# A change to a kernel

A Trainium2 kernel in Tile. Each change is traced through the code before it is run; then its result is given, and at the end why.

## The inputs

From the reference program:

~~~python
D_MODEL = 1024
BATCH = 1
SEQ = 256
DEPTH = 1
MEM_LEN = 256
CONV_W = 512
CONV_WIDTH = 3
ATT_HEADS = 8
ATT_DH = 64
ATT_W = ATT_HEADS * ATT_DH
MOBA_BLOCK = 256
MOBA_TOPK = 3
Q_CHUNK = 16
MEM_HEADS = 4
MEM_DH = 128
MEM_W = MEM_HEADS * MEM_DH
NUM_BUCKETS = 32
MAX_EXACT = NUM_BUCKETS // 2
MAX_DISTANCE = 1024
D_FF = 2816
FFN_CONV_WIDTH = 3
N_BRANCHES = 3
RMS_EPS = 1e-6
NEG = -1e30
IN_SPLITS = [CONV_W, CONV_W, CONV_W, ATT_W, ATT_W, ATT_W, MEM_W, D_MODEL, D_MODEL, D_MODEL]
IN_COLS = sum(IN_SPLITS)
IN_OFFSETS = list(np.cumsum(IN_SPLITS)[:-1])
kernel_name = "hybrid_conv_moba_mem_gated_block"
_drawn_inputs = setup_inputs
def setup_inputs(seed: int = 0) -> dict:
    key = jax.random.key(seed)
    ks = jax.random.split(key, 20)
    def nrm(k, shape, scale):
        return jax.random.normal(k, shape, jnp.float32) * scale
    def gain(k):
        return 1.0 + nrm(k, (DEPTH, D_MODEL), 0.05)
    return {
        "x": nrm(ks[0], (BATCH, SEQ, D_MODEL), 1.0),
        "mem": nrm(ks[1], (BATCH, MEM_LEN, D_MODEL), 1.0),
        "rel_bias": nrm(ks[2], (NUM_BUCKETS, ATT_HEADS), 0.5),
        "g_pre_mix": gain(ks[3]),
        "g_post_mix": gain(ks[4]),
        "g_pre_ffn": gain(ks[5]),
        "g_post_ffn": gain(ks[6]),
        "g_mem": gain(ks[7]),
        "w_in": nrm(ks[8], (DEPTH, D_MODEL, IN_COLS), D_MODEL ** -0.5),
        "b_gate": nrm(ks[9], (DEPTH, N_BRANCHES * D_MODEL), 0.01),
        "conv_mix_w": nrm(ks[10], (DEPTH, CONV_WIDTH, CONV_W), CONV_WIDTH ** -0.5),
        "w_conv_out": nrm(ks[11], (DEPTH, CONV_W, D_MODEL), CONV_W ** -0.5),
        "w_attn_out": nrm(ks[12], (DEPTH, ATT_W, D_MODEL), ATT_W ** -0.5),
        "w_mem_kv": nrm(ks[13], (DEPTH, D_MODEL, 2 * MEM_W), D_MODEL ** -0.5),
        "w_mem_out": nrm(ks[14], (DEPTH, MEM_W, D_MODEL), MEM_W ** -0.5),
        "w_out": nrm(ks[15], (DEPTH, D_MODEL, D_MODEL), D_MODEL ** -0.5),
        "w_up": nrm(ks[16], (DEPTH, D_MODEL, 2 * D_FF), D_MODEL ** -0.5),
        "ffn_conv_w": nrm(ks[17], (DEPTH, FFN_CONV_WIDTH, 2 * D_FF), FFN_CONV_WIDTH ** -0.5),
        "ffn_conv_b": nrm(ks[18], (DEPTH, 2 * D_FF), 0.01),
        "w_down": nrm(ks[19], (DEPTH, D_FF, D_MODEL), D_FF ** -0.5),
    }
def setup_inputs(seed=0):
    import zlib
    import numpy as np
    out = dict(_drawn_inputs(seed))
    spreads = {}
    factors = {'g_mem': 8.0, 'b_gate': 8.0, 'ffn_conv_b': 6.877, 'rel_bias': 4.922}
    for name, (base, spread) in spreads.items():
        noise = np.random.default_rng([zlib.crc32(name.encode()), seed]).standard_normal(out[name].shape)
        drawn = base * np.exp(spread * noise) if base else spread * noise
        out[name] = __import__('jax').numpy.asarray(drawn.astype(out[name].dtype))
    for name, factor in factors.items():
        out[name] = (out[name] * factor).astype(out[name].dtype)
    return out
~~~

## The kernel

This version passes the check below. Lines that stand in the diff are not repeated here, as marked.

~~~python
import math
from contextlib import ExitStack
import numpy as np
import concourse.bass as bass
import concourse.tile as tile
from concourse import mybir
from concourse._compat import with_exitstack
# ... lines 8 to 13 stand in the diff
PSUM = bass.MemoryType.PSUM
P = 128
D = 1024
S = 256
KT = D // P
NT = S // P
H = 8
DH = 64
HM = 4
CW = 512
DFF = 2816
NFB = DFF // P
NB = 32
# ... lines 27 to 32 stand in the diff
    nf = np.maximum(n, NB // 2).astype(np.float32)
    large = NB // 2 + (np.log(nf / np.float32(NB // 2)) / np.float32(math.log(1024 / (NB // 2)))
                       * np.float32(NB - NB // 2)).astype(np.int32)
    bucket = np.where(n < NB // 2, n, np.minimum(large, NB - 1))
    table = np.zeros((NB + 1, TOEP), np.float32)
    table[bucket, np.arange(TOEP)] = 1.0
    table[:, dist < 0] = 0.0
    table[NB, dist < 0] = NEG
    return table
@with_exitstack
def trunk(ctx, tc, x, mem, rel_bias, g_pre_mix, g_post_mix, g_pre_ffn, g_post_ffn, g_mem, w_in, b_gate,
          conv_mix_w, w_conv_out, w_attn_out, w_mem_kv, w_mem_out, w_out, w_up, ffn_conv_w, ffn_conv_b,
          w_down, buckets, out):
    nc = tc.nc
    const = ctx.enter_context(tc.tile_pool(name="const", bufs=1))
    sb = ctx.enter_context(tc.tile_pool(name="sb", bufs=1))
    wp = ctx.enter_context(tc.tile_pool(name="wp", bufs=1))
    wk = ctx.enter_context(tc.tile_pool(name="wk", bufs=2))
    ps = ctx.enter_context(tc.tile_pool(name="ps", bufs=4, space=PSUM))
    dr = ctx.enter_context(tc.tile_pool(name="dr", bufs=1, space=bass.MemoryType.DRAM))
    def f32(ap):
        return ap.bitcast(F32)
    def bank(name="mm"):
# ... lines 56 to 208 stand in the diff
    nc.vector.tensor_copy(brow, pb[:H, :TOEP])
    bd = dr.tile([H, P, TOEP], F32, name="bd")
    nc.gpsimd.dma_start(bd, brow[:, None, :].broadcast_to([H, P, TOEP]))
# ... lines 212 to 310 stand in the diff
                    nc.scalar.activation(sg[:, i * S:(i + 1) * S], p[:, i * S:(i + 1) * S], AF.Tanh, scale=0.5,
# ... lines 312 to 376 stand in the diff
            fs.append(up(c))
        if c == 0:
# ... lines 379 to 402 stand in the diff
          "ffn_conv_b", "w_down")
def kernel(**inputs):
    import concourse.bacc as bacc
    from concourse.bass_utils import run_bass_kernel_spmd
    nc = bacc.Bacc("TRN2", target_bir_lowering=False, num_devices=1)
    arrays, args = {}, []
    for name in _NAMES + ("buckets",):
        if name == "buckets":
            a = rel_bucket_table()
        else:
            a = np.asarray(inputs[name])
            if name not in _FLAT and name != "rel_bias":
                a = a[0]
        a = np.ascontiguousarray(a)
        arrays[f"in_{name}_dram"] = a
        args.append(nc.dram_tensor(f"in_{name}_dram", a.shape, mybir.dt.from_np(a.dtype), kind="ExternalInput").ap())
    out = nc.dram_tensor("out_0_dram", (S, D), F32, kind="ExternalOutput").ap()
    with tile.TileContext(nc) as tc:
        trunk(tc, *args, out)
    r = run_bass_kernel_spmd(nc, [arrays], core_ids=[0])
    return r.results[0]["out_0_dram"].reshape(1, S, D)
~~~

## The check

Each version is built for the chip and then run in the instruction-level simulator with its race detector on. The run must end, and the outputs must be finite and agree with the reference within bounds. A version can fail by a data race, a semaphore race, a deadlock, NaN or inf, wrong values, a read of memory that it has not written, or a refusal by the build. The simulator fills memory that was never written with NaN and refuses most reads of bytes that still belong to an earlier tile. Tile gives a tile its slot at its first write; tiles of one tag take their slots in the order in which the code first writes them, while other ready work may be reordered; a deadlock over slots is found when the kernel is built. The race detector takes semaphore waits and drains, with what follows from them, as order. Queue order serves between TensorE's matmuls and transposes, except in the row-tile case below; on another engine it does not order a compute instruction's write after an earlier compute instruction's read, whatever the distance. It also counts as data races, when nothing orders them, two engines on one PSUM bank and 32-partition quadrant, reads included; two matmuls from different row tiles of one tiling mode into one bank and quadrant; and two Pool instructions in which different Q7 cores both read or both write the same 16 partitions, the cores being counted from each operand's start partition. A wait on an engine's compute instruction covers its earlier compute instructions. Most reads of SBUF or PSUM bytes last written under another tensor's name are refused, padding included.

## Change 1, to the kernel above

~~~diff
--- before.py
+++ after.py
@@ -8,6 +8,7 @@
 from concourse.masks import make_identity
 F32 = mybir.dt.float32
 F32R = mybir.dt.float32r
+BF16 = mybir.dt.bfloat16
 AF = mybir.ActivationFunctionType
 ALU = mybir.AluOpType
 AX = mybir.AxisListType
@@ -27,6 +28,8 @@
 NEG = -1e30
 EPS = 1e-6
 TOEP = 384
+WARM = 14
+YB = 6
 def rel_bucket_table():
     dist = 255 - np.arange(TOEP)
     n = np.maximum(dist, 0)
@@ -56,153 +59,240 @@
         return ps.tile([P, 512], F32, tag="mm", name=name, bufs=4)
     def acc(name):
         return ps.tile([P, D], F32, tag="acc", name=name, bufs=2)
-    xs, mems = [], []
     x_sb = sb.tile([P, NT, D], F32, tag="x", name="x_sb")
     m_sb = sb.tile([P, NT, D], F32, tag="E", name="m_sb")
-    for t in range(NT):
-        nc.sync.dma_start(m_sb[:, t], mem[t * P:(t + 1) * P, :])
-    rows = const.tile([64, P], F32, name="rows")
+    def load_tokens(dst, src, c):
+        nc.sync.dma_start(dst[:, :, c:c + 512], src[:, c:c + 512].rearrange("(t p) c -> p t c", p=P))
+    load_tokens(m_sb, mem, 0)
+    misc = sb.tile([P, 1024], F32, tag="z", name="misc")
+    rows, rows2, bk = misc[:64, :P], misc[:, P:3 * P].rearrange("p (a b) -> p a b", b=P), misc[:NB + 1, 512:512 + TOEP]
     r0 = 0
-    for name, src, n in (("gm", g_mem, 8), ("gp", g_pre_mix, 8), ("gf", g_pre_ffn, 8), ("bg", b_gate, 24),
-                         ("cw", conv_mix_w, 12)):
+    for src, n in ((g_mem, 8), (g_pre_mix, 8), (g_pre_ffn, 8), (b_gate, 24), (conv_mix_w, 12)):
         nc.scalar.dma_start(rows[r0:r0 + n, :], src.rearrange("a (n p) -> (a n) p", p=P))
         r0 += n
-    for t in range(NT):
-        nc.scalar.dma_start(x_sb[:, t], x[t * P:(t + 1) * P, :])
-    rows2 = const.tile([P, 2, P], F32, name="rows2")
     nc.gpsimd.dma_start(rows2[:88, 0], ffn_conv_w[0:2, :].rearrange("a (n p) -> (a n) p", p=P))
     nc.gpsimd.dma_start(rows2[:44, 1], ffn_conv_w[2:3, :].rearrange("a (n p) -> (a n) p", p=P))
     nc.gpsimd.dma_start(rows2[44:88, 1], ffn_conv_b.rearrange("a (n p) -> (a n) p", p=P))
     rb = const.tile([NB + 1, H], F32, name="rb")
+    warm = wk.tile([P, 512], BF16, tag="junk", name="warm", bufs=1)
+    ident = const.tile([P, P], F32, name="ident")
+    ones = const.tile([P, P], F32, name="ones")
+    mhalf = const.tile([P, 1], F32, name="mhalf")
+    nc.vector.memset(warm, 0.0)
+    nc.vector.memset(ones, 1.0)
+    nc.vector.memset(mhalf, -0.5)
     nc.vector.memset(rb, 1.0)
+    make_identity(nc, ident)
     nc.gpsimd.dma_start(rb[:NB], rel_bias)
-    bk = const.tile([NB + 1, TOEP], F32, name="bk")
     nc.gpsimd.dma_start(bk, buckets)
-    ident = const.tile([P, P], F32, name="ident")
-    make_identity(nc, ident)
-    mhalf = const.tile([P, 1], F32, name="mhalf")
-    nc.vector.memset(mhalf, -0.5)
-    def load(view, shape):
-        raw = wp.tile([P, 2048], F32, tag="raw", name="raw", bufs=4)
-        v = raw[:, :shape[0] * shape[1]].rearrange("p (a b) -> p a b", b=shape[1])
-        nc.sync.dma_start(v, view)
-        return v
-    def split(v, kt, n):
-        hi = wp.tile([P, 1024], F32R, tag="wh", name="wh", bufs=5).rearrange("p (a b) -> p a b", b=n)
-        lo = wp.tile([P, 1024], F32R, tag="wl", name="wl", bufs=5).rearrange("p (a b) -> p a b", b=n)
-        nc.scalar.activation(hi, v, AF.Copy)
-        nc.vector.tensor_tensor(lo, v, f32(hi), ALU.subtract)
-        return hi, lo
-    def cols(w, c0, n, kt=KT):
-        per = min(2048 // kt, n)
-        for c in range(c0, c0 + n, per):
-            v = load(w[:, c:c + per].rearrange("(k p) c -> p k c", p=P), (kt, per))
-            for b in range(0, per, 1024 // kt):
-                hi, lo = split(v[:, :, b:b + 1024 // kt], kt, 1024 // kt)
-                for j in range(0, 1024 // kt, P):
-                    yield hi[:, :, j:j + P], lo[:, :, j:j + P]
-    def ktiles(w, c0, n):
+    NCH = DFF // 256
+    grans, pieces = [], []
+    def plan_cols(w, c0, n):
         kt = w.shape[0] // P
-        per = 2048 // n
-        for k in range(0, kt, per):
-            v = load(w[k * P:(k + per) * P, c0:c0 + n].rearrange("(k p) c -> p k c", p=P), (per, n))
-            for b in range(0, per, 1024 // n):
-                hi, lo = split(v[:, b:b + 1024 // n], 1024 // n, n)
-                for j in range(1024 // n):
-                    yield hi[:, j], lo[:, j]
-    def mm_cols(dst, wh, wl, ah, al, kt=KT):
+        step = 1024 // kt
+        for c in range(c0, c0 + n, 256):
+            m = min(256, n)
+            grans.append((w[:, c:c + m].rearrange("(k p) c -> p k c", p=P), kt, m))
+            for b in range(0, m, step):
+                pieces.append((len(grans) - 1, slice(0, kt), slice(b, b + step)))
+    def plan_ktiles(w, c0, n, per=None):
+        per = per or 2048 // n
+        step = 1024 // n
+        for k in range(0, w.shape[0] // P, per):
+            grans.append((w[k * P:(k + per) * P, c0:c0 + n].rearrange("(k p) c -> p k c", p=P), per, n))
+            for b in range(0, per, step):
+                pieces.append((len(grans) - 1, slice(b, b + step), slice(0, n)))
+    plan_ktiles(w_mem_kv, 512, 512, 2)
+    plan_cols(w_mem_kv, 0, 512)
+    plan_ktiles(w_in, 2560, 512)
+    for c0 in (1536, 2048, 3072, 512, 1024, 0):
+        plan_cols(w_in, c0, 512)
+    for q in range(4):
+        for n, w in enumerate((w_conv_out, w_attn_out, w_mem_out)):
+            plan_cols(w_in, 3584 + n * D + q * 256, 256)
+            plan_cols(w, q * 256, 256)
+    plan_ktiles(w_out, 0, D)
+    downs = []
+    for c in range(NCH + 1):
+        if c < NCH:
+            plan_cols(w_up, DFF + c * 256, 256)
+            plan_cols(w_up, c * 256, 256)
+        if c:
+            plan_ktiles(w_down[(c - 1) * 256:c * 256], 0, D)
+    RAWS, PARTS, AHEAD = 3, 5, 3
+    raws, parts = [], []
+    used, freed = 0, 0
+    def load_until(n):
+        while len(raws) < min(n, len(grans)):
+            view, a, b = grans[len(raws)]
+            raw = wp.tile([P, 2048], F32, tag="raw", name="raw", bufs=RAWS)
+            v = raw[:, :a * b].rearrange("p (a b) -> p a b", b=b)
+            nc.sync.dma_start(v, view)
+            raws.append(v)
+    def split_until(n):
+        while len(parts) < min(n, len(pieces), freed + PARTS):
+            g, ra, rb_ = pieces[len(parts)]
+            load_until(g + RAWS)
+            v = raws[g][:, ra, rb_]
+            n_ = v.shape[2]
+            hi = wp.tile([P, 1024], F32R, tag="wh", name="wh", bufs=PARTS).rearrange("p (a b) -> p a b", b=n_)
+            lo = wp.tile([P, 1024], F32R, tag="wl", name="wl", bufs=PARTS).rearrange("p (a b) -> p a b", b=n_)
+            nc.scalar.activation(hi, v, AF.Copy)
+            nc.vector.tensor_tensor(lo, v, f32(hi), ALU.subtract)
+            parts.append((hi, lo))
+    def weights(hold=False):
+        nonlocal used, freed
+        if not hold:
+            freed = used
+        split_until(used + 1 + AHEAD)
+        used += 1
+        return parts[used - 1]
+    def mm_cols(dst, wh, wl, ah, al):
+        kt = wh.shape[1]
         for k in range(kt):
             nc.tensor.matmul(dst, wh[:, k], ah[:, k], start=(k == 0), stop=False)
             nc.tensor.matmul(dst, wh[:, k], al[:, k], start=False, stop=False)
             nc.tensor.matmul(dst, wl[:, k], ah[:, k], start=False, stop=(k == kt - 1))
     def mm_ktile(dsts, wh, wl, ah, al, first, last):
-        n = len(dsts)
-        for i, d in enumerate(dsts):
-            nc.tensor.matmul(d, ah, wh[:, i * 512:(i + 1) * 512], start=first, stop=False)
-        for i, d in enumerate(dsts):
-            nc.tensor.matmul(d, ah, wl[:, i * 512:(i + 1) * 512], start=False, stop=False)
-        for i, d in enumerate(dsts):
-            nc.tensor.matmul(d, al, wh[:, i * 512:(i + 1) * 512], start=False, stop=last)
+        for a, w in ((ah, wh), (ah, wl), (al, wh)):
+            for d, c in dsts:
+                nc.tensor.matmul(d, a, w[:, c:c + 512], start=(first and w is wh and a is ah),
+                                 stop=(last and a is al))
+    def mm3(dst, a, b, first=True, last=True):
+        for n, (i, j) in enumerate(((0, 0), (0, 1), (1, 0))):
+            nc.tensor.matmul(dst, a[i], b[j], start=(first and n == 0), stop=(last and n == 2))
     def hilo(hi, lo, src, scale=1.0):
         nc.scalar.activation(hi, src, AF.Copy, scale=scale)
         if isinstance(scale, float) and scale == 1.0:
             nc.vector.tensor_tensor(lo, src, f32(hi), ALU.subtract)
         else:
             nc.vector.scalar_tensor_tensor(lo, src, scale, f32(hi), op0=ALU.mult, op1=ALU.subtract)
-    def rstd_of(src, name):
-        junk = wk.tile([P, D], F32, tag="pT", name="junk")
-        ss = wk.tile([P, 1], F32, tag="ss", name="ss", bufs=4)
-        nc.scalar.activation(junk, src, AF.Square, accum_out=ss)
-        ms = wk.tile([P, 1], F32, tag="ms", name="ms", bufs=4)
-        nc.vector.tensor_scalar(ms, ss, 1.0 / D, EPS, op0=ALU.mult, op1=ALU.add)
-        r = wk.tile([P, 1], F32, tag="r", name=name, bufs=4)
+    def small(name, n=1):
+        return wk.tile([P, n], F32, tag=f"small{n}", name=name, bufs=8)
+    def square(src, ss):
+        junk = wk.tile([P, 512], F32, tag="junk", name="junk", bufs=1)
+        nc.scalar.activation(junk[:, :src.shape[-1]], src, AF.Square, scale=D ** -0.5, accum_out=ss)
+    def rstd_of(parts_, name):
+        ms = small("ms")
+        if len(parts_) == 2:
+            nc.vector.tensor_scalar(ms, parts_[0], parts_[1], EPS, op0=ALU.add, op1=ALU.add)
+        else:
+            nc.vector.tensor_scalar(ms, parts_[0], EPS, None, op0=ALU.add)
+        r = small(name)
         nc.gpsimd.tensor_tensor(r, ms, mhalf, op=ALU.pow)
         return r
+    def rstd_full(src, name):
+        ss = small("ss", 2)
+        for i in range(2):
+            square(src[:, i * 512:(i + 1) * 512], ss[:, i:i + 1])
+        return rstd_of([ss[:, 0:1], ss[:, 1:2]], name)
+    def spread(rs, name):
+        dg = wk.tile([P, NT, P], F32, tag="dg", name="dg", bufs=1)
+        for t in range(NT):
+            nc.vector.tensor_scalar_mul(dg[:, t], ident, rs[t])
+        p = bank("sp")
+        for t in range(NT):
+            nc.tensor.matmul(p[:, t * P:(t + 1) * P], ones, dg[:, t], start=True, stop=True)
+        r = const.tile([P, S], F32, name=name)
+        nc.vector.tensor_copy(r, p[:, :S])
+        return r
+    def two(p):
+        return p.rearrange("p (b s) -> p b s", s=S)
+    def twice(r):
+        return r[:, None, :].broadcast_to([P, 2, S])
+    def tok(t):
+        return slice(t * P, (t + 1) * P)
+    def transpose_pair(dst, src, g, k):
+        p = bank("tp")
+        for kk in range(2):
+            for t in range(NT):
+                nc.tensor.transpose(p[:, kk * S + t * P:kk * S + (t + 1) * P],
+                                    src[:, t, (k + kk) * P:(k + kk + 1) * P], ident)
+        for kk in range(2):
+            hilo(dst[:, 0, k + kk], dst[:, 1, k + kk], p[:, kk * S:(kk + 1) * S], g[:, k + kk:k + kk + 1])
+    def blocks(nb, a, evac):
+        p, wh, wl = None, None, None
+        for b in range(nb):
+            if wh is None:
+                wh, wl = weights()
+                at = 0
+            if b % 2 == 0:
+                p = bank("ft")
+            mm_cols(p[:, (b % 2) * S:(b % 2 + 1) * S], wh[:, :, at:at + P], wl[:, :, at:at + P], a[:, 0], a[:, 1])
+            at += P
+            if at == wh.shape[2]:
+                wh = None
+            if b % 2:
+                evac(b - 1, p)
+            yield
+    def run(gen):
+        for _ in gen:
+            pass
+    def to_parts(dst, scale=1.0):
+        return lambda b, p: hilo(dst[:, 0, b:b + 2], dst[:, 1, b:b + 2], two(p), scale)
+    load_until(1)
+    load_tokens(m_sb, mem, 512)
+    load_until(2)
+    pw = bank("pw")
+    for _ in range(WARM):
+        nc.tensor.matmul(pw, warm[:, :P], warm, start=True, stop=True)
+    par = const.tile([P, 60], F32, name="par")
     pt = bank("pt")
     nc.tensor.transpose(pt[:, :60], rows[:60, :], ident[:60, :60])
-    par = const.tile([P, 60], F32, name="par")
     nc.vector.tensor_copy(par, pt[:, :60])
     gm, gp, gf, bg, cw = par[:, 0:8], par[:, 8:16], par[:, 16:24], par[:, 24:48], par[:, 48:60]
     bgh = const.tile([P, 24], F32, name="bgh")
+    memT = sb.tile([P, 2, KT, S], F32R, tag="A", name="memT")
+    mv = sb.tile([P, 2, NT, CW], F32R, tag="E", name="mv")
+    pv = acc("pmv")
+    for k in range(0, KT, 2):
+        transpose_pair(memT, m_sb, gm, k)
+        wh, wl = weights()
+        for j in range(2):
+            for t in range(NT):
+                mm_ktile([(pv[:, t * 512:(t + 1) * 512], 0)], wh[:, j], wl[:, j], memT[:, 0, k + j, tok(t)],
+                         memT[:, 1, k + j, tok(t)], k + j == 0, k + j == KT - 1)
+        if k == 2:
+            load_tokens(x_sb, x, 0)
+            load_tokens(x_sb, x, 512)
+    rm = [rstd_full(m_sb[:, t], "rm") for t in range(NT)]
     nc.vector.tensor_scalar_mul(bgh, bg, 0.5)
-    fw = const.tile([P, 2, 4 * NFB], F32, name="fw")
-    for i in range(2):
-        pt = bank("pt")
-        nc.tensor.transpose(pt[:, :88], rows2[:88, i], ident[:88, :88])
-        nc.vector.tensor_copy(fw[:, i], pt[:, :88])
-    def transposed(src, g, tag, name):
-        dst = sb.tile([P, 2, KT, S], F32R, tag=tag, name=name)
-        for k in range(0, KT, 2):
-            p = bank("tp")
-            for kk in range(2):
-                for t in range(NT):
-                    nc.tensor.transpose(p[:, kk * S + t * P:kk * S + (t + 1) * P],
-                                        src[t][:, (k + kk) * P:(k + kk + 1) * P], ident)
-            for kk in range(2):
-                hilo(dst[:, 0, k + kk], dst[:, 1, k + kk], p[:, kk * S:(kk + 1) * S], g[:, k + kk:k + kk + 1])
-        return dst[:, 0], dst[:, 1]
-    def normed(dst, src, name):
-        for t in range(NT):
-            nc.vector.tensor_scalar_mul(dst[:, t], src[:, t], rstd_of(src[:, t], f"{name}{t}"))
-        return [dst[:, t] for t in range(NT)]
-    mh, ml = transposed(normed(m_sb, m_sb, "rm"), gm, "A", "memT")
-    mv = sb.tile([P, 2, NT, CW], F32R, tag="E", name="mv")
-    pv = [bank("pmv0"), bank("pmv1")]
-    for k, (wh, wl) in enumerate(ktiles(w_mem_kv, 512, 512)):
-        for t in range(NT):
-            mm_ktile([pv[t]], wh, wl, mh[:, k, t * P:(t + 1) * P], ml[:, k, t * P:(t + 1) * P], k == 0, k == KT - 1)
     for t in range(NT):
-        hilo(mv[:, 0, t], mv[:, 1, t], pv[t])
-    def features(w, c0, nb, ah, al, kt, evac):
-        p = None
-        for b, (wh, wl) in enumerate(cols(w, c0, nb * P, kt)):
-            if b % 2 == 0:
-                p = bank("ft")
-            mm_cols(p[:, (b % 2) * S:(b % 2 + 1) * S], wh, wl, ah, al, kt)
-            if b % 2:
-                evac(b - 1, p)
-    def to_parts(dst, scale=1.0):
-        def evac(b, p):
-            hilo(dst[:, 0, b:b + 2], dst[:, 1, b:b + 2], p.rearrange("p (b s) -> p b s", s=S), scale)
-        return evac
+        hilo(mv[:, 0, t], mv[:, 1, t], pv[:, t * 512:(t + 1) * 512], rm[t])
+    rms = spread(rm, "rms")
     mk = sb.tile([P, 2, HM, S], F32R, tag="mk", name="mk")
-    features(w_mem_kv, 0, 4, mh, ml, KT, to_parts(mk))
+    def mk_evac(b, p):
+        y = wk.tile([P, 2, S], F32, tag="y", name="y", bufs=YB)
+        nc.vector.tensor_tensor(y, two(p), twice(rms), ALU.mult)
+        hilo(mk[:, 0, b:b + 2], mk[:, 1, b:b + 2], y)
+    gen = blocks(4, memT, mk_evac)
+    next(gen)
     xn = sb.tile([P, NT, D], F32, tag="G", name="xn")
-    hh, hl = transposed(normed(xn, x_sb, "rx"), gp, "B", "hT")
+    for t in range(NT):
+        nc.vector.tensor_scalar_mul(xn[:, t], x_sb[:, t], rstd_full(x_sb[:, t], "rx"))
+    next(gen)
+    hT = sb.tile([P, 2, KT, S], F32R, tag="B", name="hT")
+    for k in range(0, KT, 4):
+        for kk in range(k, k + 4, 2):
+            transpose_pair(hT, xn, gp, kk)
+        next(gen, None)
+    run(gen)
     vp = sb.tile([P, 2, NT, H, P], F32R, tag="A", name="vp")
     nc.gpsimd.memset(f32(vp), 0.0)
-    pv = [bank("pv0"), bank("pv1")]
-    for k, (wh, wl) in enumerate(ktiles(w_in, 2560, 512)):
-        for t in range(NT):
-            mm_ktile([pv[t]], wh, wl, hh[:, k, t * P:(t + 1) * P], hl[:, k, t * P:(t + 1) * P], k == 0, k == KT - 1)
+    pv = acc("pv")
+    for k in range(0, KT, 2):
+        wh, wl = weights()
+        for j in range(2):
+            for t in range(NT):
+                mm_ktile([(pv[:, t * 512:(t + 1) * 512], 0)], wh[:, j], wl[:, j], hT[:, 0, k + j, tok(t)],
+                         hT[:, 1, k + j, tok(t)], k + j == 0, k + j == KT - 1)
     for t in range(NT):
         for j in range(2):
-            src = pv[t].rearrange("p (h j d) -> p h j d", j=2, d=DH)[:, :, j]
+            src = pv[:, t * 512:(t + 1) * 512].rearrange("p (h j d) -> p h j d", j=2, d=DH)[:, :, j]
             hilo(vp[:, 0, t, j::2, j * DH:(j + 1) * DH], vp[:, 1, t, j::2, j * DH:(j + 1) * DH], src)
     qk = sb.tile([P, 2, 2, 4, S], F32R, tag="C", name="qk")
     qT, kT = qk[:, 0], qk[:, 1]
-    features(w_in, 1536, 4, hh, hl, KT, to_parts(qT, DH ** -0.5))
-    features(w_in, 2048, 4, hh, hl, KT, to_parts(kT))
+    run(blocks(4, hT, to_parts(qT, DH ** -0.5)))
     pb = bank("pb")
     nc.tensor.matmul(pb[:H, :TOEP], rb, bk, start=True, stop=True)
     brow = wk.tile([H, TOEP], F32, tag="e", name="brow", bufs=3)
@@ -212,99 +302,95 @@
     bias = sb.tile([P, H, S], F32, tag="bias", name="bias")
     nc.gpsimd.dma_start(bias, bass.AP(tensor=bd.tensor, offset=bd.offset + 127,
                                       ap=[[TOEP - 1, P], [P * TOEP, H], [1, S]]))
+    run(blocks(4, hT, to_parts(kT)))
+    fw = const.tile([P, 2, 4 * NFB], F32, name="fw")
+    for i in range(2):
+        pt = bank("pt")
+        nc.tensor.transpose(pt[:, :88], rows2[:88, i], ident[:88, :88])
+        nc.vector.tensor_copy(fw[:, i], pt[:, :88])
+    qm = sb.tile([P, 2, HM, S], F32R, tag="qm", name="qm")
     oT = sb.tile([P, 2, 4, S], F32R, tag="G", name="oT")
-    def softmax_rows(e, src, n, mx, scale):
-        neg = wk.tile([P, 1], F32, tag="neg", name="neg", bufs=4)
+    omT = sb.tile([P, 2, HM, S], F32R, tag="bias", name="omT")
+    pos = [None]
+    def softmax_tail(e, segs, mx, src, scale):
+        neg = small("neg", 2)
         nc.vector.tensor_scalar_mul(neg, mx, -scale)
-        sm = wk.tile([P, 1], F32, tag="sm", name="sm", bufs=4)
-        nc.scalar.activation(e, src, AF.Exp, bias=neg, scale=scale, accum_out=sm)
-        rc = wk.tile([P, 1], F32, tag="rc", name="rc", bufs=4)
+        sm = small("sm", 2)
+        for i, c in enumerate(segs):
+            nc.scalar.activation(e[:, c], src[:, c], AF.Exp, bias=neg[:, i:i + 1], scale=scale, accum_out=sm[:, i:i + 1])
+        rc = small("rc", 2)
         nc.vector.reciprocal(rc, sm)
-        nc.vector.tensor_scalar_mul(e, e, rc)
-    def attend(pair):
-        po = bank("po")
-        for j in range(2):
-            h = 2 * pair + j
-            r = slice(j * DH, (j + 1) * DH)
-            sc = bank("sc")
-            for i, (c0, n) in enumerate(((0, P), (P, S))):
-                qs = [qT[r, a, pair, i * P:(i + 1) * P] for a in range(2)]
-                ks = [kT[r, a, pair, :n] for a in range(2)]
-                nc.tensor.matmul(sc[:, c0:c0 + n], qs[0], ks[0], start=True, stop=False)
-                nc.tensor.matmul(sc[:, c0:c0 + n], qs[0], ks[1], start=False, stop=False)
-                nc.tensor.matmul(sc[:, c0:c0 + n], qs[1], ks[0], start=False, stop=True)
-            e = wk.tile([P, TOEP], F32, tag="e", name="e", bufs=3)
-            for i, (c0, n) in enumerate(((0, P), (P, S))):
-                mx = wk.tile([P, 1], F32, tag="mx", name="mx", bufs=4)
-                es = e[:, c0:c0 + n]
-                nc.vector.tensor_tensor_reduce(es, sc[:, c0:c0 + n], bias[:, h, S - n:], 1.0, -3e38, ALU.add, ALU.max, mx)
-                softmax_rows(es, es, n, mx, 1.0)
-            pp = bank("pp")
-            for i, (src, dst) in enumerate(((0, 0), (P, P), (2 * P, 2 * P))):
-                nc.tensor.transpose(pp[:, dst:dst + P], e[:, src:src + P], ident)
-            pT = wk.tile([P, 2, TOEP], F32R, tag="pT", name="pT", bufs=2)
-            hilo(pT[:, 0], pT[:, 1], pp[:, :TOEP])
-            vh = [[vp[:, a, t, h, :] for t in range(NT)] for a in range(2)]
-            for n, (a, b) in enumerate(((0, 0), (0, 1), (1, 0))):
-                nc.tensor.matmul(po[:, :S], vh[a][0], pT[:, b, :S], start=(j == 0 and n == 0), stop=False)
-            for n, (a, b) in enumerate(((0, 0), (0, 1), (1, 0))):
-                nc.tensor.matmul(po[:, P:S], vh[a][1], pT[:, b, S:], start=False, stop=(j == 1 and n == 2))
-        hilo(oT[:, 0, pair], oT[:, 1, pair], po[:, :S])
-    for pair in range(4):
-        attend(pair)
-    qm = sb.tile([P, 2, HM, S], F32R, tag="qm", name="qm")
-    features(w_in, 3072, 4, hh, hl, KT, to_parts(qm))
-    omT = sb.tile([P, 2, HM, S], F32R, tag="bias", name="omT")
+        for i, c in enumerate(segs):
+            nc.vector.tensor_scalar_mul(e[:, c], e[:, c], rc[:, i:i + 1])
+    def attend(h):
+        pair, r = h // 2, slice((h % 2) * DH, (h % 2 + 1) * DH)
+        A = acc("at")
+        sc, pp = A[:, :512], A[:, 512:]
+        segs = (slice(0, P), slice(P, TOEP))
+        for i, c in enumerate(segs):
+            mm3(sc[:, c], qT[r, :, pair, tok(i)].rearrange("p a s -> a p s"), kT[r, :, pair, :(i + 1) * P].rearrange(
+                "p a s -> a p s"))
+        e = wk.tile([P, 512], F32, tag="e", name="e", bufs=3)
+        mx = small("mx", 2)
+        for i, c in enumerate(segs):
+            nc.vector.tensor_tensor_reduce(e[:, c], sc[:, c], bias[:, h, (1 - i) * P:], 1.0, -3e38, ALU.add, ALU.max,
+                                           mx[:, i:i + 1])
+        softmax_tail(e, segs, mx, e, 1.0)
+        yield
+        for c in range(0, TOEP, P):
+            nc.tensor.transpose(pp[:, c:c + P], e[:, c:c + P], ident)
+        pT = wk.tile([P, 2, 512], F32R, tag="pT", name="pT", bufs=2)
+        hilo(pT[:, 0, :TOEP], pT[:, 1, :TOEP], pp[:, :TOEP])
+        yield
+        if h % 2 == 0:
+            pos[0] = bank("po")
+        po = pos[0]
+        mm3(po[:, :S], [vp[:, a, 0, h] for a in range(2)], [pT[:, b, :S] for b in range(2)], h % 2 == 0, False)
+        mm3(po[:, P:S], [vp[:, a, 1, h] for a in range(2)], [pT[:, b, S:TOEP] for b in range(2)], False, h % 2 == 1)
+        if h % 2:
+            hilo(oT[:, 0, pair], oT[:, 1, pair], po[:, :S])
+        yield
     def attend_mem(h):
-        sc = bank("scm")
-        for i in range(NT):
-            for n, (a, b) in enumerate(((0, 0), (0, 1), (1, 0))):
-                nc.tensor.matmul(sc[:, i * S:(i + 1) * S], qm[:, a, h, i * P:(i + 1) * P], mk[:, b, h, :],
-                                 start=(n == 0), stop=(n == 2))
-        mx = wk.tile([P, 2], F32, tag="mxm", name="mxm", bufs=2)
-        nc.vector.tensor_reduce(mx, sc.rearrange("p (i s) -> p i s", s=S), axis=AX.X, op=ALU.max)
-        e = wk.tile([P, 512], F32, tag="e", name="em", bufs=3)
-        for i in range(NT):
-            softmax_rows(e[:, i * S:(i + 1) * S], sc[:, i * S:(i + 1) * S], S, mx[:, i:i + 1], P ** -0.5)
-        pp = bank("ppm")
+        A = acc("at")
+        sc, pp = A[:, :512], A[:, 512:]
+        segs = (slice(0, S), slice(S, 2 * S))
+        for i, c in enumerate(segs):
+            mm3(sc[:, c], [qm[:, a, h, tok(i)] for a in range(2)], [mk[:, b, h] for b in range(2)])
+        mx = small("mx", 2)
+        nc.vector.tensor_reduce(mx, two(sc), axis=AX.X, op=ALU.max)
+        e = wk.tile([P, 512], F32, tag="e", name="e", bufs=3)
+        softmax_tail(e, segs, mx, sc, P ** -0.5)
+        yield
         for m in range(NT):
             for i in range(NT):
-                nc.tensor.transpose(pp[:, m * S + i * P:m * S + (i + 1) * P],
-                                    e[:, i * S + m * P:i * S + (m + 1) * P], ident)
-        pT = wk.tile([P, 2, 512], F32R, tag="pT", name="pTm", bufs=2)
+                nc.tensor.transpose(pp[:, m * S + i * P:m * S + (i + 1) * P], e[:, i * S + m * P:i * S + (m + 1) * P],
+                                    ident)
+        pT = wk.tile([P, 2, 512], F32R, tag="pT", name="pT", bufs=2)
         hilo(pT[:, 0], pT[:, 1], pp)
-        po = bank("pom")
+        yield
+        po = bank("po")
         for m in range(NT):
-            for n, (a, b) in enumerate(((0, 0), (0, 1), (1, 0))):
-                nc.tensor.matmul(po[:, :S], mv[:, a, m, h * P:(h + 1) * P], pT[:, b, m * S:(m + 1) * S],
-                                 start=(m == 0 and n == 0), stop=(m == NT - 1 and n == 2))
+            mm3(po[:, :S], [mv[:, a, m, h * P:(h + 1) * P] for a in range(2)],
+                [pT[:, b, m * S:(m + 1) * S] for b in range(2)], m == 0, m == NT - 1)
         hilo(omT[:, 0, h], omT[:, 1, h], po[:, :S])
-    for h in range(HM):
-        attend_mem(h)
+        yield
     z = sb.tile([P, 4, S], F32, tag="z", name="z")
-    features(w_in, 512, 4, hh, hl, KT,
-             lambda b, p: nc.scalar.activation(z[:, b:b + 2], p.rearrange("p (b s) -> p b s", s=S), AF.Copy))
-    features(w_in, 1024, 4, hh, hl, KT,
-             lambda b, p: nc.vector.tensor_tensor(z[:, b:b + 2], p.rearrange("p (b s) -> p b s", s=S), z[:, b:b + 2],
-                                                  ALU.mult))
     cT = sb.tile([P, 2, 4, S], F32R, tag="cT", name="cT")
     def conv_tail(t, src, w0, w1):
         nc.vector.scalar_tensor_tensor(t[:, 1:], src[:, :S - 1], w1, t[:, 1:], op0=ALU.mult, op1=ALU.add)
         nc.vector.scalar_tensor_tensor(t[:, 2:], src[:, :S - 2], w0, t[:, 2:], op0=ALU.mult, op1=ALU.add)
     def conv_evac(b, p):
-        y = wk.tile([P, 2, S], F32, tag="y", name="y", bufs=4)
+        y = wk.tile([P, 2, S], F32, tag="y", name="y", bufs=YB)
         for i in range(2):
             nc.scalar.activation(y[:, i], z[:, b + i], AF.Copy, scale=cw[:, 8 + b + i:9 + b + i])
             conv_tail(y[:, i], z[:, b + i], cw[:, b + i:b + i + 1], cw[:, 4 + b + i:5 + b + i])
-        nc.vector.tensor_tensor(y, p.rearrange("p (b s) -> p b s", s=S), y, ALU.mult)
+        nc.vector.tensor_tensor(y, two(p), y, ALU.mult)
         hilo(cT[:, 0, b:b + 2], cT[:, 1, b:b + 2], y)
-    features(w_in, 0, 4, hh, hl, KT, conv_evac)
-    mg = sb.tile([P, 2, KT, S], F32R, tag="C", name="mg")
-    branches = ((w_conv_out, cT), (w_attn_out, oT), (w_mem_out, omT))
+    merged = {}
     def merge(q):
         total = None
-        for n, (w, yT) in enumerate(branches):
-            sg = wk.tile([P, 2 * S], F32, tag="y", name="sg", bufs=4)
+        for n, yT in enumerate((cT, oT, omT)):
+            sg = wk.tile([P, 2 * S], F32, tag="y", name="sg", bufs=YB)
             def gate_evac(b, p):
                 for i in range(2):
                     c = 8 * n + 2 * q + i
@@ -312,65 +398,102 @@
                                          bias=bgh[:, c:c + 1])
             def out_evac(b, p):
                 nc.vector.scalar_tensor_tensor(sg, sg, 1.0, p, op0=ALU.add, op1=ALU.mult)
-            features(w_in, 3584 + n * D + q * S, 2, hh, hl, KT, gate_evac)
-            features(w, q * S, 2, yT[:, 0], yT[:, 1], 4, out_evac)
+            yield from blocks(2, hT, gate_evac)
+            yield from blocks(2, yT, out_evac)
             if total is None:
                 total = sg
             else:
                 nc.vector.tensor_tensor(total, total, sg, ALU.add)
-        hilo(mg[:, 0, 2 * q:2 * q + 2], mg[:, 1, 2 * q:2 * q + 2], total.rearrange("p (b s) -> p b s", s=S), 0.5)
-    for q in range(4):
-        merge(q)
+        mg = merged["mg"]
+        hilo(mg[:, 0, 2 * q:2 * q + 2], mg[:, 1, 2 * q:2 * q + 2], two(total), 0.5)
+    def fill():
+        yield from blocks(4, hT, to_parts(qm))
+        yield from blocks(4, hT, lambda b, p: nc.scalar.activation(z[:, b:b + 2], two(p), AF.Copy))
+        yield from blocks(4, hT, lambda b, p: nc.vector.tensor_tensor(z[:, b:b + 2], two(p), z[:, b:b + 2], ALU.mult))
+        yield from blocks(4, hT, conv_evac)
+        merged["mg"] = sb.tile([P, 2, KT, S], F32R, tag="C", name="mg")
+        for q in range(4):
+            yield from merge(q)
+    filler = fill()
+    heads = [attend(h) for h in range(H)] + [attend_mem(h) for h in range(HM)]
+    next(heads[0])
+    for i, it in enumerate(heads):
+        next(filler)
+        next(filler)
+        next(it)
+        if i + 1 < len(heads):
+            next(heads[i + 1])
+        next(filler)
+        next(it)
+    run(filler)
+    mg = merged["mg"]
     gains = sb.tile([P, 2, D], F32, tag="cT", name="gains")
     nc.scalar.dma_start(gains[:, 0], g_post_mix.broadcast_to([P, D]))
     nc.scalar.dma_start(gains[:, 1], g_post_ffn.broadcast_to([P, D]))
-    def halves(p):
-        return [p[:, :512], p[:, 512:]]
-    def tok(t):
-        return slice(t * P, (t + 1) * P)
+    HALVES = ((0, slice(0, 512)), (1, slice(512, D)))
+    def post_norm(p, res, gain, dst, name, wait=None):
+        ss = small("ss", 2)
+        y = wk.tile([P, D], F32, tag="pT", name="yo", bufs=2)
+        for i, c in HALVES:
+            square(p[:, c], ss[:, i:i + 1])
+            nc.vector.tensor_tensor(y[:, c], p[:, c], gain[:, c], ALU.mult)
+        r = rstd_of([ss[:, 0:1], ss[:, 1:2]], name)
+        for i, c in HALVES:
+            nc.vector.scalar_tensor_tensor(dst[:, c], y[:, c], r, res[:, c], op0=ALU.mult, op1=ALU.add)
+            if wait:
+                wait(i, c)
     po = [acc("po0"), acc("po1")]
     held = []
-    for k, (wh, wl) in enumerate(ktiles(w_out, 0, D)):
-        if k < 4:
+    def down_tile(p, a, ktiles_, n, by_half=False):
+        for cs in ((0,), (512,)) if by_half else ((0, 512),):
+            for k, ah, al, wh, wl in ktiles_:
+                mm_ktile([(p[:, c:c + 512], c) for c in cs], wh, wl, ah, al, k == 0, k == n - 1)
+    def parts_of(a, k, j, t, w):
+        return (k, a[:, 0, j, tok(t)], a[:, 1, j, tok(t)], w[0][:, 0], w[1][:, 0])
+    for k in range(KT):
+        w = weights(hold=k > KT - 4)
+        if k < KT - 4:
             for t in range(NT):
-                mm_ktile(halves(po[t]), wh, wl, mg[:, 0, k, tok(t)], mg[:, 1, k, tok(t)], k == 0, False)
+                down_tile(po[t], mg, [parts_of(mg, k, k, t, w)], KT)
         else:
-            mm_ktile(halves(po[0]), wh, wl, mg[:, 0, k, tok(0)], mg[:, 1, k, tok(0)], False, k == KT - 1)
-            held.append((k, wh, wl))
-    for k, wh, wl in held:
-        mm_ktile(halves(po[1]), wh, wl, mg[:, 0, k, tok(1)], mg[:, 1, k, tok(1)], False, k == KT - 1)
+            held.append((k, w))
+            if k < KT - 2:
+                down_tile(po[0], mg, [parts_of(mg, k, k, 0, w)], KT)
+    down_tile(po[0], mg, [parts_of(mg, k, k, 0, w) for k, w in held[2:]], KT, True)
     x1 = sb.tile([P, NT, D], F32, tag="qm", name="x1")
-    h2n = sb.tile([P, NT, D], F32, tag="G", name="h2n")
-    for t in range(NT):
-        r = rstd_of(po[t], "ro")
-        nc.vector.scalar_tensor_tensor(x1[:, t], po[t], r, gains[:, 0], op0=ALU.mult, op1=ALU.mult)
-        nc.vector.tensor_tensor(x1[:, t], x1[:, t], x_sb[:, t], ALU.add)
-        r = rstd_of(x1[:, t], "r2")
-        nc.vector.tensor_scalar_mul(h2n[:, t], x1[:, t], r)
-    h2h, h2l = transposed([h2n[:, t] for t in range(NT)], gf, "B", "h2T")
+    post_norm(po[0], x_sb[:, 0], gains[:, 0], x1[:, 0], "ro")
+    r2 = [rstd_full(x1[:, 0], "r2")]
+    down_tile(po[1], mg, [parts_of(mg, k, k, 1, w) for k, w in held[:2]], KT)
+    down_tile(po[1], mg, [parts_of(mg, k, k, 1, w) for k, w in held[2:]], KT, True)
+    h2T = sb.tile([P, 2, KT, S], F32R, tag="B", name="h2T")
+    post_norm(po[1], x_sb[:, 1], gains[:, 0], x1[:, 1], "ro")
+    for k in range(0, KT, 2):
+        transpose_pair(h2T, x1, gf, k)
+    r2.append(rstd_full(x1[:, 1], "r2"))
+    r2s = spread(r2, "r2s")
     pf = [acc("pf0"), acc("pf1")]
-    NCH = DFF // 256
     def up(c):
         res = []
-        for half in range(2):
-            u = wk.tile([P, 2 * S], F32, tag="y", name="u", bufs=4)
+        for half in (1, 0):
+            u = wk.tile([P, 2 * S], F32, tag="y", name="u", bufs=YB)
             res.append(u)
             def evac(b, p):
+                v = wk.tile([P, 2, S], F32, tag="y", name="v", bufs=YB)
+                nc.vector.tensor_tensor(v, two(p), twice(r2s), ALU.mult)
                 for i in range(2):
                     fb = half * NFB + 2 * c + i
                     w0, w1 = fw[:, 0, fb:fb + 1], fw[:, 0, 2 * NFB + fb:2 * NFB + fb + 1]
                     w2, bb = fw[:, 1, fb:fb + 1], fw[:, 1, 2 * NFB + fb:2 * NFB + fb + 1]
-                    src, d = p[:, i * S:(i + 1) * S], u[:, i * S:(i + 1) * S]
-                    nc.scalar.activation(d, src, AF.Identity, bias=bb, scale=w2)
-                    conv_tail(d, src, w0, w1)
-            features(w_up, half * DFF + c * 256, 2, h2h, h2l, KT, evac)
-        a, g = res
+                    d = u[:, i * S:(i + 1) * S]
+                    nc.scalar.activation(d, v[:, i], AF.Identity, bias=bb, scale=w2)
+                    conv_tail(d, v[:, i], w0, w1)
+            run(blocks(2, h2T, evac))
+        g, a = res
         nc.scalar.activation(a, a, AF.Gelu_apprx_tanh)
         nc.vector.tensor_tensor(a, a, g, ALU.mult)
         f = sb.tile([P, 2, 2, S], F32R, tag=("mk", "z", "bias")[c % 3], name="f")
-        hilo(f[:, 0], f[:, 1], a.rearrange("p (b s) -> p b s", s=S))
+        hilo(f[:, 0], f[:, 1], two(a))
         return f
-    downs = ktiles(w_down, 0, D)
     fs, held = [], []
     for c in range(NCH + 1):
         if c < NCH:
@@ -379,24 +502,19 @@
             continue
         f = fs[c - 1]
         for j in range(2):
-            wh, wl = next(downs)
+            w = weights(hold=(c == NCH and j == 1))
             k = 2 * (c - 1) + j
-            for t in range(NT):
-                if t and c > NCH - 1:
-                    held.append((k, j, wh, wl))
-                    continue
-                mm_ktile(halves(pf[t]), wh, wl, f[:, 0, j, tok(t)], f[:, 1, j, tok(t)], k == 0, k == NFB - 1)
-    for k, j, wh, wl in held:
-        f = fs[k // 2]
-        mm_ktile(halves(pf[1]), wh, wl, f[:, 0, j, tok(1)], f[:, 1, j, tok(1)], False, k == NFB - 1)
+            if c < NCH:
+                for t in range(NT):
+                    down_tile(pf[t], f, [parts_of(f, k, j, t, w)], NFB)
+            else:
+                held.append((k, j, w))
+    y_out = sb.tile([P, NT, D], F32, tag="G", name="y_out")
     for t in range(NT):
-        r = rstd_of(pf[t], "rf")
-        y = wk.tile([P, D], F32, tag="pT", name="yo")
-        for i in range(2):
-            c = slice(i * 512, (i + 1) * 512)
-            nc.vector.scalar_tensor_tensor(y[:, c], pf[t][:, c], r, gains[:, 1, c], op0=ALU.mult, op1=ALU.mult)
-            nc.vector.tensor_tensor(y[:, c], y[:, c], x1[:, t, c], ALU.add)
-            nc.sync.dma_start(out[tok(t), c], y[:, c])
+        down_tile(pf[t], f, [parts_of(f, k, j, t, w) for k, j, w in held], NFB, True)
+    for t in range(NT):
+        post_norm(pf[t], x1[:, t], gains[:, 1], y_out[:, t], "rf",
+                  lambda i, c: nc.sync.dma_start(out[tok(t), c], y_out[:, t, c]))
 _FLAT = ("g_pre_mix", "g_post_mix", "g_pre_ffn", "g_post_ffn", "g_mem", "b_gate", "ffn_conv_b")
 _NAMES = ("x", "mem", "rel_bias", "g_pre_mix", "g_post_mix", "g_pre_ffn", "g_post_ffn", "g_mem", "w_in", "b_gate",
           "conv_mix_w", "w_conv_out", "w_attn_out", "w_mem_kv", "w_mem_out", "w_out", "w_up", "ffn_conv_w",
~~~

### Trace

1. Hunks in order.
- Constants: `BF16`, `WARM = 14`, `YB = 6`.
- Setup: `misc` (tag "z") holds `rows`, `rows2`, `bk`. New tiles `warm` (tag "junk", bufs 1) and `ones`.
- Weights: a plan `grans`/`pieces`, "raw" at 3 slots, "wh"/"wl" at 5, `AHEAD = 3`.
- Helpers: `mm3`, `small`, `square`, `spread`, `transpose_pair`, `blocks`.
- Memory branch: `memT` from raw `m_sb`, `pv = acc`, `rm` computed after the loop, `mv` on tag "E".
- Attention: generators on `acc("at")`, interleaved with `fill()`; `po` from "mm"; `mg` on "C"; `omT` on "bias".
- Tail: `post_norm`, `down_tile`, `r2s`, `v` on "y", `y_out` on "G".

2. Plan against consumption. Order: mv, mk, v (2560), q, k, qm (3072), 512, 1024, 0, merges, `w_out`, up gate half then value half, down.
- `plan_cols` with kt=8: step 128, two pieces per 256 columns, so `blocks(4)` takes 4 pieces.
- With kt=4: step 256, one piece, and `at` runs 0, 128, 256, so one `weights()` per `blocks(2)`.
- `plan_ktiles(w_mem_kv, 512, 512, 2)`: per 2, step 2, 4 pieces for 4 trips. For `w_in` 2560: per 4, step 2, 4 pieces.
- `up` runs `half in (1, 0)` with `g, a = res`, matching the plan of `DFF + c*256` first. The orders agree.

3. Slots of "raw". Splitting granule g calls `load_until(g + 3)`, loading up to g+2, whose slot held g−1. All pieces of g−1 were split earlier. For "wh": piece n < `freed + 5` reuses the slot of n−5 < `freed`, whose matmuls were traced before that `weights()` call. In `w_out`, k=4 sets `freed = used`, and k=5..7 hold: four live pieces, with the limit at `freed + 5`. No cycle in these.

4. Tag "E". `mv` is first written by `hilo(mv..., rm[t])`, after `rstd_full(m_sb[:, t])`, the last read of `m_sb`. `pv` does not depend on `mv`, so the single slot passes on cleanly.

5. Tag "z". `misc` is last read by the `rows2` transposes after the kT blocks; `z` is first written in `fill()`. Reads stay in `rows[:60]` (8+8+8+24+12 = 60), `rows2[:88]` and `bk`, all written by DMA. Column ranges 0–127, 128–383 and 512–895 are disjoint.

6. `pw`: 14 matmuls of the zeroed `warm`, never read. The tile is released after its last write. `junk` takes the "junk" slot only at the first `square`, long after those matmuls.

7. Scaling. `square` with `scale=D ** -0.5` sums x²/D, and `rstd_of` adds both halves and `EPS`. In `spread`, out[m, t·128+j] = Σₚ ident[p,j]·rs[t][p] = rs[t][j], the per-token factor on columns that `mk_evac` and `up` need. Both matmuls are single start/stop groups in one bank; the Trainium skill, PSUM — Partial Sum Buffer, states that a start clears bits and not data, so columns 0–127 survive. Lifetimes in "small1" (8 slots): `r2[0]` is followed by ms, ro, ms, r2 only before `spread` reads it.

8. The head loop by hand. Each trip i has three `next(filler)`, so trip i runs filler steps 3i+1..3i+3. `fill()` yields: qm 1–4, z 5–8, z·h 9–12, conv 13–16, merge(0) 17–28, merge(1) 29–40.
- qm is complete in trip 1, long before `attend_mem(0)` starts in trip 7.
- In merge(0): n=0 gate 17–18, out 19–20; n=1 gate 21–22, out 23–24; n=2 gate 25–26, out 27–28.

9. Is `oT` complete when `blocks(2, oT, out_evac)` reads it? Step 23 is the second `next(filler)` of trip 7 (steps 22, 23, 24). `mm_cols` has kt=4 and reads `a[:, 0][:, k]` for k=0..3, that is `oT[:, :, pair]` for all four pairs. Pair 3 is written by `hilo(oT[:, 0, pair], ...)` in the third stage of `attend(7)`, the final `next(it)` of trip 7. That comes after steps 23 and 24. So in trace order the matmuls at k=3 read `oT[:, 0, 3]` and `oT[:, 1, 3]` before any write; pairs 0–2 were written in trips 1, 3, 5. Tile records dependencies in trace order, so the later write is made to wait for this read. `oT` sits in slot "G", whose previous holder is `xn`. Per partition pair 3 high part is bytes 3072–4095, low part 7168–8191, both inside `xn`'s 8 KiB. Those bytes were last written under the name `xn`, and such a read is refused.

10. `omT` in the same walk. `blocks(2, omT, ...)` is steps 27–28: step 27 is the third `next(filler)` of trip 8, before the final `next(it)` of `attend_mem(0)`, which is the first write of `omT`. So `omT` is read before anything at all wrote it, and at step 28 (trip 9) only head 0 exists. A read before the first write means the tile has no slot yet; how the builder treats this the Trainium skill does not say. If it gives a slot there, "bias" is free after the last bias read in trip 6, and the bytes are `bias`'s. merge(1) reads `oT` at steps 35–36, complete by then, and `omT` at 39–40, after the loop.

11. Slots during the interleave.
- "acc", 2 slots: A(h+1) is first written in trip h after the transposes of h; A(h−1) was last read by the `pT` hilo in trip h−1. Two live.
- "mm", 4 slots: `po` of a pair lives across two trips, with at most one open "ft" bank plus banks whose evacuations were traced earlier. No cycle.
- "C": `mg` is first written at step 28, after the last `qk` read in trip 6.
- "y", 6 slots: at most three `sg` live, and in `up` two `u` plus one `v`.

12. PSUM space: "mm" 4 banks plus "acc" 2×2 banks makes 8, as before. `sc` and `pp` are separate banks of A. Heads with `r` at partitions 0 and 64 write different tiles. `pv` halves are separate banks, one group each.

13. SBUF per partition in KiB. sb: x 8, E 8, z 4, A 16, mk 8, G 8, B 16, C 16, bias 8, qm 8, cT 8 = 108. wp: 24+20+20 = 64. wk: junk 2, dg 1, y 12, e 6, pT 8, small under 1 = 30. const about 4.5. The total of about 206.5 is near 208 KiB. In bytes: 110592 + 65536 + 29696 + small 512 (32 B × 16) + const (512+512+32+64+256+96+1024+1024+704 = 4224) = 210560, against about 212,800. It fits by about 2.2 KiB, given 32-byte padding.

14. Tail. `down_tile(..., True)` uses start only at k==0 and stop at n−1, per bank. `post_norm` has ScalarE and VectorE reading one bank, which Tile serialises. `y_out` takes "G" after the last `oT` read; the lambda runs inside its own trip of t.

15. Ranking. The read of `oT` pair 3 at step 23 occurs on every schedule and precedes the `omT` read at step 27. The builder may refuse the never-written `omT` first, which the printed lines cannot settle. The forecast is a refused read of bytes still belonging to `xn`.

Verdict before the run: it reads memory that it has not written, or goes out of bounds (chance of passing: 2 in 100).

### Result

The version read memory that it had not written, or went out of bounds.

~~~text
RuntimeError: Attempt to read data for sbuf tensor oT_809 (id: 113) accessed memory that's potentially conflicting with
  - xn_314 (line 270, id: 55)
~~~

## Trying a fix

Step 9 found this: the message's `oT_809` (id 113) is the unwritten pair 3, read in slot "G" over `xn_314` (id 55, line 270). Step 10 names the same slip for `omT`. Both reads must follow their last writes; two filler steps per trip supply that without reordering weights.

~~~diff
--- before.py
+++ after.py
@@ -420,5 +420,4 @@
     for i, it in enumerate(heads):
         next(filler)
-        next(filler)
         next(it)
         if i + 1 < len(heads):
~~~

Trip i now runs filler steps 2i+1 and 2i+2. The `oT` read at step 23 falls in trip 11, after pair 3 is written in trip 7; 24 steps end inside the loop, so `omT` at step 27 waits for `run(filler)`. `qm` is complete in trip 1, before its first read in trip 7. No tile is added. The remaining risk is a fault in the tail, which the failed run may not have reached. Chance of passing: 87 in 100.

The patched version passed the check.

The pass confirms that running two filler steps per trip cures both early reads, and no fault in the tail showed; the patched version was not run on a chip. It gives up some interleaving: 24 filler steps instead of 36 run inside the loop. That is slightly more order than needed, since steps 25 and 26, the gate of the third branch, read neither `oT` nor `omT` and could run in the last trip.

## Why change 1 failed

The rule comes from the code and the check: for most reads, the matmuls' reads here among them, every part of a tile that is read must be written, in trace order, before that read, because Tile orders a later write after an earlier read and cannot supply the missing value. Before the change every `attend(pair)` and `attend_mem(h)` had finished before `merge` began. The code settles harm on a chip (not run): heads 6 and 7 would enter the first 256 attention-branch columns as leftover `xn` values.

The trace in hindsight. Step 9 decided it, with the right cause; its counts hold on recount.

Step 11 dates the first write of `mg` one step early: `blocks` yields after the evacuation of step 28, and `hilo(mg[:, 0, 2 * q:2 * q + 2], ...)` is traced only when `merge` resumes, at step 29; that is still after the last `qk` read. Step 13 has two slips. "const about 4.5" with "about 206.5" should be 4.1 and 205.6 KiB. In "512+512+32+64", `rb` and `mhalf` take 32 bytes each under the step's own padding, so const is 4192 and the total 210528. The build accepted the space.

The doubt of steps 10 and 15 is settled: the builder did not refuse the early `omT` read. The run never reported that read, and the patched version does not have it.

To carry over. When generators are interleaved by counted `next()` calls, number the yields and find, for each slice of a tile that one generator writes and another reads, the step of its last write and of its first read. A contraction over all slices needs every slice written earlier in trace order.
